# A change to a kernel

A Trainium2 kernel in Tile for eight cores. Each change is traced through the code before it is run; then its result is given, and at the end why.

## The inputs

From the reference program:

~~~python
D_MODEL = 1024
BATCH = 1
SEQ = 512
DEPTH = 2
N_META = 16
N_A_LAYERS = DEPTH // 2
N_B_LAYERS = DEPTH - N_A_LAYERS
POOL_WINDOWS = (2, 4, 8, 16)
POOL_GROUP = D_MODEL // len(POOL_WINDOWS)
SB_HEADS = 16
SB_HEAD_DIM = D_MODEL // SB_HEADS
Q_BLOCK = 128
PEER_HEADS = 8
PEER_N_KEYS = 128
PEER_N_EXPERTS = PEER_N_KEYS * PEER_N_KEYS
PEER_TOPK = 16
PEER_QUERY_DIM = 256
PEER_HALF = PEER_QUERY_DIM // 2
PEER_CHUNK = 16
EPS = 1e-6
kernel_name = "yoco_pool_stickbreak_peer"
_drawn_inputs = setup_float32
def setup_float32(seed: int = 0) -> dict:
    key = jax.random.key(0)
    ks = jax.random.split(key, 16)
    f = jnp.float32
    D = D_MODEL
    nrm = lambda k, shape, s: jax.random.normal(k, shape, f) * s
    return {
        "x": jax.random.normal(ks[0], (BATCH, SEQ, D), f),
        "meta_tokens": nrm(ks[1], (N_META, D), 1.0),
        "norm_mix": 1.0 + nrm(ks[2], (DEPTH, D), 0.02),
        "norm_ffn": 1.0 + nrm(ks[3], (DEPTH, D), 0.02),
        "pool_w": nrm(ks[4], (N_A_LAYERS, len(POOL_WINDOWS), POOL_GROUP, POOL_GROUP), POOL_GROUP ** -0.5),
        "pool_scale": 0.5 + nrm(ks[5], (N_A_LAYERS, D), 0.05),
        "kv_norm": 1.0 + nrm(ks[6], (D,), 0.02),
        "w_kv": nrm(ks[7], (D, 2 * D), D ** -0.5),
        "k_norm": 1.0 + nrm(ks[8], (SB_HEAD_DIM,), 0.02),
        "w_q": nrm(ks[9], (N_B_LAYERS, D, D), D ** -0.5),
        "q_norm": 1.0 + nrm(ks[10], (N_B_LAYERS, SB_HEAD_DIM), 0.02),
        "w_o": nrm(ks[11], (N_B_LAYERS, D, D), D ** -0.5),
        "peer_wq": nrm(ks[12], (DEPTH, D, PEER_HEADS * PEER_QUERY_DIM), D ** -0.5),
        "peer_keys": nrm(ks[13], (DEPTH, PEER_HEADS, 2, PEER_N_KEYS, PEER_HALF), PEER_HALF ** -0.5),
        "peer_u": nrm(ks[14], (DEPTH, PEER_N_EXPERTS, D), D ** -0.5),
        "peer_v": nrm(ks[15], (DEPTH, PEER_N_EXPERTS, D), 0.25),
    }
def setup_float32(seed=0):
    import zlib
    import numpy as np
    out = dict(_drawn_inputs(seed))
    spreads = {}
    factors = {'norm_mix': 2.785, 'kv_norm': 3.449, 'k_norm': 6.424, 'q_norm': 6.15}
    for name, (base, spread) in spreads.items():
        noise = np.random.default_rng([zlib.crc32(name.encode()), seed]).standard_normal(out[name].shape)
        drawn = base * np.exp(spread * noise) if base else spread * noise
        out[name] = __import__('jax').numpy.asarray(drawn.astype(out[name].dtype))
    for name, factor in factors.items():
        out[name] = (out[name] * factor).astype(out[name].dtype)
    return out
def setup_inputs():
    return {k: jnp.asarray(v).astype(jnp.bfloat16) for k, v in setup_float32(0).items()}
~~~

## The kernel

This version passes the check below. Parts that the changes do not touch are left out, as marked.

~~~python
import numpy as np
import ml_dtypes
import concourse.bass as bass
from concourse import mybir
BF = mybir.dt.bfloat16
F32 = mybir.dt.float32
U32 = mybir.dt.uint32
AF = mybir.ActivationFunctionType
OP = mybir.AluOpType
AX = mybir.AxisListType
GROUPS = [list(range(8))]
NEG = -30000.0
EPS = 1e-6
WINDOWS = (2, 4, 8, 16)
ROWN = [16, 8, 5, 4, 3, 2, 2, 2]
NCAND = 50
TIE = 1e-4
def input_shard_spec():
    core = ("core_a", "core_b", "hbm")
    return {
        "peer_u": (None, core, None),
        "peer_v": (None, core, None),
        "w_q": (None, None, core),
    }
def _band_tables():
    band = np.zeros((8, 96, 4, 66), np.float32)
    rc = np.zeros((8, 66, 4), np.float32)
    for r in range(8):
# ... lines 29 to 35 left out
        for c in range(66):
            pos = 16 + 64 * r + c if c < 64 else 2 * r + (c - 64)
            for g, w in enumerate(WINDOWS):
                cnt = min(pos + 1, w)
                for p in range(pos - cnt + 1, pos + 1):
                    band[r, rows[p], g, c] += 1.0
# ... lines 42 to 44 left out
def kernel(tc, ins, outs):
    from contextlib import ExitStack
    with ExitStack() as es:
        _body(tc, ins, outs, es)
def _body(tc, ins, outs, es):
# ... lines 50 to 59 left out
    dr = es.enter_context(tc.tile_pool(name="dr", bufs=2, space=bass.MemoryType.DRAM))
# ... lines 61 to 90 left out
    xin = wk.tile([96, 1024], BF, name="xin", tag="S1")
# ... lines 92 to 95 left out
    xown = wk.tile([66, 1024], BF, name="xown", tag="act")
    nc.sync.dma_start(out=xown[0:64, :], in_=x[0, bass.ds(pid * 64, 64), :])
    nc.sync.dma_start(out=xown[64:66, :], in_=meta[bass.ds(pid * 2, 2), :])
    cbt = consts.tile([128, 640], BF, name="cbt")
# ... lines 100 to 105 left out
    qs = consts.tile([128, 25], F32, name="qs")
    nc.gpsimd.dma_start(out=qs[:], in_=qs_d[:, :])
    qm = consts.tile([16, 49], F32, name="qm")
    nc.gpsimd.dma_start(out=qm[:], in_=qm_d[:, :])
    qsb = consts.tile([128, 17], BF, name="qsb")
    qmb = consts.tile([16, 17], BF, name="qmb")
    nc.gpsimd.tensor_copy(out=qsb[:], in_=qs[:, 0:17])
    nc.gpsimd.tensor_copy(out=qmb[:], in_=qm[:, 0:17])
    band = consts.tile([96, 4, 66], BF, name="band")
    nc.sync.dma_start(out=band[:], in_=band_d[bass.ds(pid, 1), :, :].rearrange("o p (g t) -> (o p) g t", g=4))
    rc = consts.tile([66, 4], F32, name="rc")
    nc.sync.dma_start(out=rc[:], in_=rc_d[bass.ds(pid, 1), :].rearrange("o (t g) -> (o t) g", g=4))
    mhalf = consts.tile([128, 1], F32, name="mhalf")
    nc.vector.memset(mhalf[:], -0.5)
    def bcast(ap1024, rows, name, tag):
        t = consts.tile([rows, 1024], BF, name=name, tag=tag)
        nc.gpsimd.dma_start(out=t[:], in_=ap1024.broadcast_to([rows, 1024]))
        return t
    g_mix0 = bcast(ins["norm_mix"][0:1, :], 96, "g_mix0", "gA")
    pw = wk.tile([128, 4, 2, 256], BF, name="pw", tag="split")
    nc.gpsimd.dma_start(out=pw[:], in_=ins["pool_w"][0].rearrange("g (k p) d -> p g k d", p=128))
    psc = wk.tile([66, 1024], BF, name="psc", tag="S2")
    nc.gpsimd.dma_start(out=psc[:], in_=ins["pool_scale"][0:1, :].broadcast_to([66, 1024]))
    g_ffn0 = bcast(ins["norm_ffn"][0:1, :], 66, "g_ffn0", "gC")
    def load_wq(layer, after=None, lazy=False):
        t = big.tile([128, 8, 2048], BF, name="wq", tag="wq")
        if after is not None:
            nc.gpsimd.tensor_copy(out=t[:, 0, 0:2048:512], in_=after[:, 0:4, 0, 0])
        src = ins["peer_wq"][layer].rearrange("(q d) n -> q d n", d=8)
        kt = wk.tile([128, 16, 128], BF, name="knat", tag="qT")
        nc.sync.dma_start(out=kt[:], in_=ins["peer_keys"][layer].rearrange("h p (m r) c -> (h p m) r c", r=16))
        def part(k):
            nc.sync.dma_start(out=t[:, :, 512 * k:512 * k + 512], in_=src[:, :, 512 * k:512 * k + 512])
        if lazy:
            return t, kt, part
        for k in range(4):
            part(k)
        return t, kt
    def load_v(layer, after=None):
        t = big.tile([128, 16, 1024], BF, name="vw")
        if after is not None:
            nc.gpsimd.tensor_copy(out=t[0:1, 0:16:4, 0:1], in_=after)
        src = ins["peer_v"][layer].rearrange("(i p) d -> p i d", p=128)
        for k in range(0, 16, 4):
            nc.sync.dma_start(out=t[:, k:k + 4, :], in_=src[:, k:k + 4, :])
        return t
    def load_u(layer, lazy=False):
        ut = big.tile([128, 4, 2048, 2], BF, name="ut", tag="ut")
        ut32 = ut[:].rearrange("q b e p -> q b (e p)").bitcast(F32)
        src = ins["peer_u"][layer].rearrange("(e r) (a f) -> a r e f", r=32, a=4)
        blocks = {}
        def part(k):
            t = blocks[k] = un.tile([128, 8, 256], BF, name="unat", tag="unat")
            for a in range(4):
                nc.sync.dma_start(out=t[32 * a:32 * a + 32, :, :], in_=src[a, :, 8 * k:8 * k + 8, :])
        def flip(k):
            t32 = blocks[k][:].rearrange("q e f -> q (e f)").bitcast(F32).rearrange("q (e c b) -> q e b c", e=8, b=4)
            o32 = ut32[:, :, 256 * k:256 * k + 256].rearrange("q b (e r) -> q e b r", e=8)
            for b in range(4):
                nc.vector.transpose(out=o32[:, :, b, :], in_=t32[:, :, b, :])
        if lazy:
            return ut, part, flip
        for k in range(8):
            part(k)
            flip(k)
        return ut
    def transpose_k(kt):
        t = wk.tile([128, 16, 128], BF, name="keysT", tag="keysT")
        tv = t[:].rearrange("c h n -> c (h n)").rearrange("c (q r) -> c r q", r=16)
        for b in range(2):
            p = ps.tile([128, 8, 128], BF, name="ps")
            for k in range(8):
                nc.tensor.transpose(p[:, k, :], kt[:, b * 8 + k, :], identb)
            nc.any.tensor_copy(out=tv[:, b * 8:(b + 1) * 8, :], in_=p[:])
        return t
    def rstd_of(src, rows, junk):
        ss = st.tile([rows, 1], F32, name="ss")
        nc.scalar.activation(junk[:], src, AF.Square, accum_out=ss[:])
        nc.vector.tensor_scalar(ss[:], ss[:], 1.0 / 1024, EPS, OP.mult, OP.add)
        r = st.tile([rows, 1], F32, name="rs")
        nc.gpsimd.tensor_tensor(out=r[:], in0=ss[:], in1=mhalf[0:rows, :], op=OP.pow)
        return r
    def rstd_sum(T, n=2):
        ss = st.tile([T, 1], F32, name="ss")
        nc.vector.reduce_sum(out=ss[:], in_=ssq[0:T, 0:n], axis=AX.X)
        nc.vector.tensor_scalar(ss[:], ss[:], 1.0 / 1024, EPS, OP.mult, OP.add)
        r = st.tile([T, 1], F32, name="rs")
        nc.gpsimd.tensor_tensor(out=r[:], in0=ss[:], in1=mhalf[0:T, :], op=OP.pow)
        return r
    def to_T(hn, T):
        p = ps.tile([128, 8, 128], BF, name="ps")
        for d in range(8):
            nc.tensor.transpose(p[:, d, 0:T], hn[:, d * 128:(d + 1) * 128], identb[0:T, 0:T])
        t = wk.tile([128, 8, T], BF, name="hnT", tag="hnT")
        nc.vector.tensor_copy(out=t[:], in_=p[:, :, 0:T])
        return t
    def allgather(dst, src, pattern="R p k t -> S p R k t"):
        with tc.collective(replica_groups=GROUPS, shared_outs=[dst], sems=1) as cc:
            (recv,) = cc.sems
            inc = cc.remote_dma_broadcast_einops(dst, src, remote_sem=recv, repeat=pattern)
            cc.wait_inc(recv, inc, acquire=[dst])
    def alltoall(dst, src, pattern="R p S f -> S p R f"):
        with tc.collective(replica_groups=GROUPS, shared_outs=[dst], sems=1) as cc:
            (recv,) = cc.sems
            inc = cc.remote_dma_broadcast_einops(dst, src, remote_sem=recv, rearrange=pattern)
            cc.wait_inc(recv, inc, acquire=[dst])
    u0, upart, flip = load_u(0, lazy=True)
    wq0, kn0, wpart = load_wq(0, lazy=True)
    for k in range(4):
        wpart(k)
    for k in range(8):
        upart(k)
    hn0 = wk.tile([96, 1024], BF, name="hn0", tag="hn")
    r0 = rstd_of(xin[:], 96, hn0)
    hf0 = wk.tile([96, 1024], F32, name="hf0", tag="qf")
    scratch = big.tile([96, 2, 1024], BF, name="vw")
    hl0 = scratch[:, 0]
    pooled = wk.tile([128, 2, 8, 66], BF, name="pooled", tag="hnT2")
    h = wk.tile([66, 1024], F32, name="h")
    ssq = wk.tile([66, 4], F32, name="ssq")
    hnj = wk.tile([66, 1024], BF, name="hnj", tag="rr")
    with tc.manual_schedule(engines={mybir.EngineType.PE, mybir.EngineType.DVE, mybir.EngineType.Activation}):
        pb, pm = {}, {}
        for s in range(7):
            if s < 4:
                g = s
                sl = slice(g * 256, g * 256 + 256)
                nc.vector.scalar_tensor_tensor(out=hf0[:, sl], in0=xin[:, sl], scalar=r0[:], in1=g_mix0[:, sl],
                                               op0=OP.mult, op1=OP.mult)
                nc.scalar.copy(hn0[:, sl], hf0[:, sl])
            if 1 <= s < 5:
                g = s - 1
                sl = slice(g * 256, g * 256 + 256)
                nc.vector.tensor_tensor(out=hl0[:, sl], in0=hf0[:, sl], in1=hn0[:, sl], op=OP.subtract)
                pb[g] = ps.tile([128, 2, 66], F32, name="ps")
                for k in range(2):
                    c0 = g * 256 + k * 128
                    nc.tensor.matmul(pb[g][:, k, :], lhsT=hn0[:, c0:c0 + 128], rhs=band[:, g, :], start=True, stop=False)
                    nc.tensor.matmul(pb[g][:, k, :], lhsT=hl0[:, c0:c0 + 128], rhs=band[:, g, :], start=False, stop=True)
                nc.scalar.copy(pooled[:, 0, 2 * g:2 * g + 2, :], pb[g][:])
            if 2 <= s < 6:
                g = s - 2
                nc.vector.tensor_tensor(out=pooled[:, 1, 2 * g:2 * g + 2, :], in0=pb[g][:],
                                        in1=pooled[:, 0, 2 * g:2 * g + 2, :], op=OP.subtract)
                pm[g] = ps.tile([66, 256], F32, name="ps")
                for k in range(4):
                    nc.tensor.matmul(pm[g][:], lhsT=pooled[:, k // 2, 2 * g + k % 2, :], rhs=pw[:, g, k % 2, :],
                                     start=(k == 0), stop=(k == 3))
            if s >= 3:
                g = s - 3
                sl = slice(g * 256, g * 256 + 256)
                tmp = st.tile([66, 256], F32, name="mixs")
                nc.vector.scalar_tensor_tensor(out=tmp[:], in0=pm[g][:], scalar=rc[:, g:g + 1], in1=psc[:, sl],
                                               op0=OP.mult, op1=OP.mult)
                eng = nc.gpsimd if g < 3 else nc.vector
                eng.tensor_tensor(out=h[:, sl], in0=tmp[:], in1=xown[:, sl], op=OP.add)
                nc.scalar.activation(hnj[:, sl], h[:, sl], AF.Square, accum_out=ssq[:, g:g + 1])
    early = transpose_k(kn0)
    todo = list(range(8))
    def turn(layer, n=1):
        for _ in range(n):
            if layer == 0 and todo:
                flip(todo.pop(0))
    def fold_load():
        gl = consts.tile([18, 128], BF, name="gl")
        nc.sync.dma_start(out=gl[0:8, :], in_=ins["norm_mix"][1].rearrange("(k p) -> k p", p=128))
        nc.sync.dma_start(out=gl[8:16, :], in_=ins["kv_norm"].rearrange("(k p) -> k p", p=128))
        for a in range(2):
            nc.sync.dma_start(out=gl[16:17, a * 64:a * 64 + 64], in_=ins["q_norm"][0:1, :])
            nc.sync.dma_start(out=gl[17:18, a * 64:a * 64 + 64], in_=ins["k_norm"][:].unsqueeze(0))
        wqk = wk.tile([128, 2, 8, 128], BF, name="wqk", tag="keysT")
        wva = wk.tile([128, 8, 128], BF, name="wva", tag="hnT2")
        wqa = [wqk[:, 0], wqk[:, 1], wva[:]]
        wkv = ins["w_kv"].rearrange("(k p) c -> p k c", p=128)
        nc.sync.dma_start(out=wqa[0], in_=ins["w_q"][0].rearrange("(k p) c -> p k c", p=128))
        nc.sync.dma_start(out=wqa[1], in_=wkv[:, :, bass.ds(pid * 128, 128)])
        nc.sync.dma_start(out=wqa[2], in_=wkv[:, :, bass.ds(pid * 128 + 1024, 128)])
        return gl, wqa
    def fold(gl, wqa):
        pg = ps.tile([128, 18], BF, name="ps")
        nc.tensor.transpose(pg[:], gl[:], identb[0:18, 0:18])
        gT = consts.tile([128, 18], F32, name="gT")
        nc.vector.tensor_copy(out=gT[:], in_=pg[:])
        gqk = consts.tile([128, 1], F32, name="gqk")
        nc.vector.tensor_tensor(out=gqk[:], in0=gT[:, 16:17], in1=gT[:, 17:18], op=OP.mult)
        for m in range(3):
            gb = gT[:, (0 if m == 0 else 8):(8 if m == 0 else 16)].unsqueeze(2).to_broadcast([128, 8, 128])
            nc.vector.tensor_tensor(out=wqa[m], in0=wqa[m], in1=gb, op=OP.mult)
        return wqa, gqk
    later = {}
    def peer(layer, h, T, wq, knat, utiles, vw, gffn, done):
        NT = 8 * T
        fine = layer == 0
        hn = wk.tile([T, 1024], BF, name="hn", tag="hn")
        r = rstd_sum(T, 4 if fine else 2)
        every = wk.tile([128, 8, 8, T], BF, name="every", tag="every")
        hnT = hnT2 = None
        if fine:
            hf = wk.tile([T, 1024], F32, name="hf", tag="qf")
            hl = scratch[0:T, 1]
            hnT2 = wk.tile([128, 2, 8, T], BF, name="hnT2", tag="hnT2")
            half = lambda x, y: x.rearrange("t (q d) -> t q d", d=8)[:, :, 4 * y:4 * y + 4]
            with tc.manual_schedule(engines={mybir.EngineType.PE, mybir.EngineType.DVE, mybir.EngineType.Activation}):
                p = [ps.tile([128, 8, 128], BF, name="ps") for _ in range(2)]
                def turned(s_, y):
                    src = (hn[:], hl)[s_]
                    for d in range(4 * y, 4 * y + 4):
                        nc.tensor.transpose(p[s_][:, d, 0:T], src[:, d:1024:8], identb[0:T, 0:T])
                for y in range(2):
                    nc.vector.scalar_tensor_tensor(out=half(hf[:], y), in0=half(h[0:T, :], y), scalar=r[:],
                                                   in1=half(gffn[0:T, :], y), op0=OP.mult, op1=OP.mult)
                    nc.scalar.copy(half(hn[:], y), half(hf[:], y))
                    turned(0, y)
                for y in range(2):
                    nc.vector.tensor_tensor(out=half(hl, y), in0=half(hf[:], y), in1=half(hn[:], y), op=OP.subtract)
                    turned(1, y)
                nc.scalar.copy(hnT2[:, 0], p[0][:, :, 0:T])
                nc.vector.tensor_copy(out=hnT2[:, 1], in_=p[1][:, :, 0:T])
            allgather(every[:], hnT2[:, 0])
        else:
            hnT = wk.tile([128, 8, T], BF, name="hnT", tag="hnT")
            nc.vector.scalar_tensor_tensor(out=hn[:], in0=h[0:T, :], scalar=r[:], in1=gffn[0:T, :], op0=OP.mult, op1=OP.mult)
            p = ps.tile([128, 8, 128], BF, name="ps")
# ... lines 329 to 331 left out
            allgather(every[:], hnT[:])
        keysT = early if fine else transpose_k(knat)
        with tc.manual_schedule(engines={mybir.EngineType.PE, mybir.EngineType.DVE, mybir.EngineType.Activation,
                                        mybir.EngineType.SP}):
            experts(layer, h, T, wq, keysT, utiles, vw, hnT, hnT2, every, done)
    def experts(layer, h, T, wq, keysT, utiles, vw, hnT, hnT2, every, done):
        fine = layer == 0
        ut = utiles
        act = wk.tile([128, 16, 8, T], BF, name="act", tag="act")
        wide = T == 64
        umm = {}
        made = []
        def unit():
            z = len(made)
            made.append(z)
            if wide:
                i, hf = z - z % 2, z % 2
                if hf == 0:
                    umm[0] = mm.tile([128, 2, 512], F32, name="mm")
                p = umm[0]
                for k in range(8):
                    nc.tensor.matmul(p[:, hf, :], lhsT=ut[:, k // 2, z * 128:(z + 1) * 128, k % 2],
                                     rhs=every[:, :, k, :], start=(k == 0), stop=(k == 7))
                if hf == 1:
                    nc.scalar.activation(act[:, i:i + 2, :, :].rearrange("j i r t -> j i (r t)"), p[:], AF.Gelu)
                return
            p = mm.tile([128, 2, 512], F32, name="mm")
            for hf in range(2):
                for k in range(8):
                    nc.tensor.matmul(p[:, hf, 0:264], lhsT=ut[:, k // 2, z * 128:(z + 1) * 128, k % 2],
                                     rhs=every[:, hf * 4:hf * 4 + 4, k, :], start=(k == 0), stop=(k == 7))
            nc.scalar.activation(act[:, z, :, :].rearrange("j (f r) t -> j f (r t)", f=2), p[:, :, 0:264], AF.Gelu)
        qT = wk.tile([128, 2, 2, 8, T], BF, name="qT", tag="qT")
        nt = 2 if fine else 1
        NQ = (T + 3) // 4
        sets = [(128, 4)] + ([(16, 1)] if fine else [])
        S = [wk.tile([128, 2, 4, 128], F32, name="S%d" % p_, tag="S%d" % p_) for p_ in (1, 2)]
        S = [[x[:, 0] for x in S], [x[:, 1] for x in S]]
        efs = [wk.tile([128, 4, 128], F32, name="e1f", tag="keysT"), wk.tile([128, 4, 128], F32, name="e2f", tag="qf")]
        es = [wk.tile([128, 2, 4, 128], BF, name="e1", tag="qT"), wk.tile([128, 2, 4, 128], BF, name="e2", tag="hn")]
        V = [[S[0]], [S[1]]]
        EF, EB = [efs], [es]
        if fine:
            mt = wk.tile([16, 1024], F32, name="mt", tag="split")
# ... lines 376 to 381 left out
            qz = wk.tile([128, 2, 2, 136], BF, name="qz")
            nc.gpsimd.memset(qz[:], 0.0)
        def query(p_, hb):
            p = ps.tile([128, 2, T], F32, name="ps")
            for hh in range(2):
                blk = (hb * 2 + hh) * 2 + p_
                for k in range(8 * nt):
                    nc.tensor.matmul(p[:, hh, :], lhsT=wq[:, k // nt, blk * 128:(blk + 1) * 128],
                                     rhs=hnT2[:, k % nt, k // nt, :] if fine else hnT[:, k, :],
                                     start=(k == 0), stop=(k == 8 * nt - 1))
            hs = slice(hb * 2, hb * 2 + 2)
            nc.scalar.copy(qT[:, 0, p_, hs, :], p[:])
            if fine:
                nc.vector.tensor_tensor(out=qT[:, 1, p_, hs, :], in0=p[:], in1=qT[:, 0, p_, hs, :], op=OP.subtract)
        def scores(p_):
            p = ps.tile([128, 4, 128], F32, name="ps")
            for hh in range(4):
                for hg in range(2):
                    hd = hg * 4 + hh
                    for s_ in range(nt):
                        nc.tensor.matmul(p[64 * hg:64 * hg + 64, hh, :], lhsT=qT[:, s_, p_, hd, 0:64],
                                         rhs=keysT[:, hd * 2 + p_, :], start=(s_ == 0), stop=(s_ == nt - 1))
            nc.scalar.copy(S[0][p_], p[:])
            if fine:
                for s_ in range(2):
                    nc.gpsimd.tensor_copy(out=qz[:, s_, p_, :].rearrange("c (h x) -> c h x", x=17)[:, :, 0:9:8],
                                          in_=qT[:, s_, p_, :, 64:66])
                pm = ps.tile([16, 128], F32, name="ps")
                for hd in range(8):
                    for s_ in range(2):
                        nc.tensor.matmul(pm[:], lhsT=qz[:, s_, p_, hd * 16:hd * 16 + 16], rhs=keysT[:, hd * 2 + p_, :],
                                         start=(hd + s_ == 0), stop=(hd + s_ == 8))
                nc.scalar.copy(V[0][1][p_], pm[:].unsqueeze(1))
        for hb in range(4):
            query(1, hb)
            if hb == 3:
                scores(1)
            query(0, hb)
        scores(0)
        turn(layer, 2)
        if fine:
            unit()
            unit()
        def small(shape, name, dt=F32):
            return [wk.tile([R, H] + shape, dt, name="%s%d" % (name, R)) for R, H in sets]
        v1, v2 = small([16], "v1"), small([16], "v2")
        x1, x2 = small([8], "x1", U32), small([8], "x2", U32)
        nm = [wk.tile([R, 2, H], F32, name="nm%d" % R) for R, H in sets]
        vs, xs = (v1, v2), (x1, x2)
        NS = range(len(sets))
        for p_ in (1, 0):
            for g in NS:
                for hd in range(sets[g][1]):
                    nc.vector.max(out=vs[p_][g][:, hd, 0:8], in_=V[0][g][p_][:, hd, :])
                nc.vector.tensor_scalar(nm[g][:, 1 - p_], vs[p_][g][:, :, 0], -1.0, None, OP.mult)
                for hd in range(sets[g][1]):
                    nc.scalar.activation(EF[g][p_][:, hd, :], V[0][g][p_][:, hd, :], AF.Exp, bias=nm[g][:, 1 - p_, hd:hd + 1])
        turn(layer)
        rr = wk.tile([128, NQ, 128], BF, name="rr", tag="rr")
        ed = dr.tile([2, T, 16, 128], BF, name="ed")
        if T % 4:
            nc.gpsimd.memset(rr[:, NQ - 1, :], 0.0)
        def ship(p_):
            ty = 1 - p_
            for g in NS:
                nc.scalar.copy(EB[g][p_][:, 0], EF[g][p_])
                nc.gpsimd.tensor_tensor(out=EB[g][p_][:, 1], in0=EF[g][p_], in1=EB[g][p_][:, 0], op=OP.subtract)
            for hg in range(2):
                nc.sync.dma_start(out=ed[ty, 0:64].rearrange("t (s h) j -> t s h j", s=2)[:, :, 4 * hg:4 * hg + 4, :],
                                  in_=es[p_][64 * hg:64 * hg + 64])
            if fine:
                for t in range(2):
                    nc.sync.dma_start(out=ed[ty, 64 + t].rearrange("(s h) j -> h s j", s=2), in_=mb[8 * t:8 * t + 8, p_])
        def fetch(p_):
            ty = 1 - p_
            for u in range(4):
                n = (T - u + 3) // 4
                sv = ed[ty, u:u + 4 * (n - 1) + 1:4, :, :]
                nc.sync.dma_start(out=rr[ty * 64 + u * 16:ty * 64 + u * 16 + 16, 0:n, :], in_=sv.rearrange("q r j -> r q j"))
        for g in NS:
            for hd in range(sets[g][1]):
                nc.vector.scalar_tensor_tensor(out=EF[g][0][:, hd, :], in0=V[0][g][0][:, hd, :], scalar=v1[g][:, hd, 3:4],
                                               in1=EF[g][0][:, hd, :], op0=OP.is_lt, op1=OP.mult)
        ship(1)
        ship(0)
        fetch(1)
        fetch(0)
        vw = vw(rr)
        if fine:
            unit()
        for p_ in (1, 0):
            for g in NS:
                for hd in range(sets[g][1]):
                    nc.vector.match_replace(out=V[1][g][p_][:, hd, :], in_to_replace=vs[p_][g][:, hd, 0:8],
                                            in_values=V[0][g][p_][:, hd, :], imm_value=-3e38)
            for g in NS:
                for hd in range(sets[g][1]):
                    nc.vector.max(out=vs[p_][g][:, hd, 8:16], in_=V[1][g][p_][:, hd, :])
        turn(layer)
        for _ in range(4 if fine else 5):
            unit()
        cand = small([NCAND], "cand")
        ca, cb = small([NCAND], "ca"), small([NCAND], "cb")
        best = small([24], "best")
        turn(layer)
        off = 0
        for a, n in enumerate(ROWN):
            for g in NS:
                R, H = sets[g]
                nc.vector.tensor_tensor(out=cand[g][:, :, off:off + n], in0=v2[g][:, :, 0:n],
                                        in1=v1[g][:, :, a:a + 1].to_broadcast([R, H, n]), op=OP.add)
            off += n
        for g in NS:
            R, H = sets[g]
            nc.vector.tensor_tensor(out=cand[g][:, :, off:off + 8], in0=v1[g][:, :, 8:16],
                                    in1=v2[g][:, :, 0:1].to_broadcast([R, H, 8]), op=OP.add)
        each = [(g, hd) for g in NS for hd in range(sets[g][1])]
        for step, (src, dst) in enumerate(((cand, ca), (ca, cb), (cb, None))):
            for g, hd in each:
                nc.vector.max(out=best[g][:, hd, 8 * step:8 * step + 8], in_=src[g][:, hd, :])
            if dst is not None:
# ... lines 503 to 506 left out
        pk = [wk.tile([R, 2, 3, H, 4], F32, name="pk%d" % R) for R, H in sets]
        for g in NS:
            R, H = sets[g]
# ... lines 510 to 520 left out
            nc.vector.tensor_tensor(out=pk[g][:, :, 0], in0=pk[g][:, :, 0],
                                    in1=nm[g][:].unsqueeze(3).to_broadcast([R, 2, H, 4]), op=OP.add)
            nc.vector.tensor_scalar(pk[g][:, :, 0], pk[g][:, :, 0], 1.0, None, OP.min)
            nc.scalar.activation(d1[g][:], d1[g][:], AF.Exp)
            nc.scalar.activation(pk[g][:, :, 0:2], pk[g][:, :, 0:2], AF.Exp)
        turn(layer)
        for p_ in (1, 0):
            for g in NS:
                for hd in range(sets[g][1]):
                    nc.vector.max_index(out=xs[p_][g][:, hd, :], in_max=vs[p_][g][:, hd, 0:8], in_values=V[0][g][p_][:, hd, :])
        pkm = [(wk.tile([128, 2, 8, 16], F32, name="pkm", tag="S1"), wk.tile([128, 2, 2, 8, 16], BF, name="pkb", tag="hnT"))]
        if fine:
            pkm.append((wk.tile([16, 2, 32, 4], F32, name="pkm", tag="S2"), wk.tile([16, 2, 2, 32, 4], BF, name="pkb16", tag="hnT2")))
        for g in NS:
            R, H = sets[g]
            for ty, xx in ((0, x1), (1, x2)):
                nc.vector.tensor_copy(out=pk[g][:, ty, 2], in_=xx[g][:, :, 0:4])
            nc.vector.reduce_sum(out=z[g][:], in_=d1[g][:], axis=AX.X)
            nc.vector.reciprocal(out=z[g][:], in_=z[g][:])
            nc.vector.tensor_tensor(out=pk[g][:, :, 1], in0=pk[g][:, :, 1],
                                    in1=z[g][:].unsqueeze(1).unsqueeze(3).to_broadcast([R, 2, H, 4]), op=OP.mult)
            nc.vector.memset(pk[g][:, 1, 1, :, 3:4], 0.0)
            turn(layer, g)
            M, q_ = (8, qs) if g == 0 else (32, qm)
            eng = nc.vector if g == 0 else nc.gpsimd
            mk = q_[:, 17:17 + M].unsqueeze(1).unsqueeze(3)
            eng.tensor_tensor(out=pkm[g][0][:], in0=pk[g][:, :, 0].rearrange("t y h a -> t y (h a)").unsqueeze(2).to_broadcast([R, 2, M, 4 * H]),
                              in1=mk.to_broadcast([R, 2, M, 4 * H]), op=OP.mult)
            for ty in range(2):
                eng.tensor_tensor(out=pkm[g][1][:, ty],
                                  in0=pk[g][:, ty, 1:3].rearrange("t k h a -> t k (h a)").unsqueeze(2).to_broadcast([R, 2, M, 4 * H]),
                                  in1=mk.to_broadcast([R, 2, M, 4 * H]), op=OP.mult)
        pkT = wk.tile([128, 2, 3, NQ], F32, name="pkT")
        def spread():
            pT = ps.tile([128, 6, 20], F32, name="ps")
            for ty in range(2):
                for k in range(3):
                    for g in NS:
                        w = pkm[g][0][:, ty] if k == 0 else pkm[g][1][:, ty, k - 1]
                        m = ((qs, qsb) if g == 0 else (qm, qmb))[k > 0]
                        nc.tensor.matmul(pT[:, 3 * ty + k, 0:NQ], lhsT=w.rearrange("t u m -> t (u m)"), rhs=m[:, 0:NQ],
                                         start=(g == 0), stop=(g == len(sets) - 1))
            nc.vector.tensor_copy(out=pkT[:].rearrange("q y k n -> q (y k) n"), in_=pT[:, :, 0:NQ])
        GG = big.tile([128, 2, 8 * 16 * T], BF, name="GG", tag="wq")
        HT = (0, 32, T)
        gview = [[GG[:, y, 128 * HT[x]:128 * HT[x + 1]].rearrange("j (c i t) -> j c i t", c=8, i=16) for x in range(2)]
                 for y in range(2)]
        Es, DO = {}, {}
        def prep(c):
            n = min(4, NQ - 4 * c)
            for ty in range(2):
                pp = ps.tile([128, 4, 128], F32, name="ps")
                nc.tensor.matmul(pp[:, 0:n, :], lhsT=sel[ty * 64:ty * 64 + 64, :], rhs=rr[ty * 64:ty * 64 + 64, 4 * c:4 * c + n, :],
                                 start=True, stop=True)
                E = ch.tile([128, 4, 128], F32, name="E%d" % ty)
                nc.scalar.copy(E[:, 0:n, :], pp[:, 0:n, :])
                Es[c, ty] = E
        def factors(c):
            n = min(4, NQ - 4 * c)
            for ty in range(2):
                O = ch.tile([128, 4, 128], BF, name="O%d" % ty)
                for q in range(n):
                    qq = 4 * c + q
                    nc.vector.tensor_scalar(O[:, q, :], iota, pkT[:, ty, 2, qq:qq + 1], pkT[:, ty, 1, qq:qq + 1],
                                            OP.is_equal, OP.mult)
                DO[c, ty] = O
            for ty in range(2):
                D = ch.tile([128, 4, 128], BF, name="D%d" % ty)
                for q in range(n):
                    qq = 4 * c + q
                    nc.vector.scalar_tensor_tensor(out=D[:, q, :], in0=Es[c, ty][:, q, :], scalar=pkT[:, ty, 0, qq:qq + 1],
                                                   in1=Es[c, ty][:, q, :], op0=OP.is_ge, op1=OP.mult)
                DO[c, ty] = (D, DO[c, ty])
        def gates(c):
            n = min(4, NQ - 4 * c)
            (D0, O0), (D1, O1) = DO[c, 0], DO[c, 1]
            for u in range(4):
                m = len([q for q in range(n) if (c * 4 + q) * 4 + u < T])
                if m == 0:
                    continue
                up = slice(32 * u, 32 * u + 32)
                pG = ps.tile([128, 4, 128], F32, name="ps")
                for q in range(m):
                    nc.tensor.matmul(pG[:, q, :], lhsT=D0[up, q, :], rhs=O0[up, q, :], start=True, stop=False,
                                     tile_position=(32 * u, 0))
                    nc.tensor.matmul(pG[:, q, :], lhsT=O1[up, q, :], rhs=D1[up, q, :], start=False, stop=True,
                                     tile_position=(32 * u, 0))
                x = 0 if c < 2 else 1
                t0 = c * 16 + u - HT[x]
                nc.scalar.copy(gview[0][x][:, :, :, t0:t0 + 4 * (m - 1) + 1:4].rearrange("j c i t -> j t (c i)"), pG[:, 0:m, :])
        def send(x):
            alltoall(GG[:, 1, 128 * HT[x]:128 * HT[x + 1]].rearrange("j (r f) -> j r f", r=8),
                     GG[:, 0, 128 * HT[x]:128 * HT[x + 1]].rearrange("j (c f) -> j c f", c=8))
        def weigh(x, i):
            nc.vector.tensor_tensor(out=act[:, i:i + 4, :, HT[x]:HT[x + 1]], in0=act[:, i:i + 4, :, HT[x]:HT[x + 1]],
                                    in1=gview[1][x][:, :, i:i + 4, :].rearrange("j r i t -> j i r t"), op=OP.mult)
        NC = (NQ + 3) // 4
        base = 9 if fine else 6
        steps = {base: [spread, lambda: prep(0)]}
        place = [base + 2 + min(c, 3) for c in range(NC)]
        for c in range(NC):
            steps.setdefault(place[c], []).append(
                lambda c=c: (factors(c), prep(c + 1) if c + 1 < NC else None, gates(c)))
            if c == 1:
                steps[place[c]].append(lambda: send(0))
        early = [z for z in range(0, 12, 4)]
        steps[place[3]].append(lambda: send(1))
        steps[place[3]].append(lambda: [weigh(0, i) for i in early])
        for z in range(len(made), 16):
            if z == 12:
                turn(layer)
            unit()
            for f in steps.pop(z, []):
                f()
        for z in sorted(steps):
            for f in steps[z]:
                f()
        weigh(0, 12)
        for i in range(0, 16, 4):
            weigh(1, i)
        if fine:
            later[2] = fold_load()
            later[0] = load_u(1)
        YY = big.tile([128, 2, 4, 8, 2, T], BF, name="YY", tag="wq")
        ys, yr = YY[:, 0], YY[:, 1]
        def values(pc):
            p = [mm.tile([128, 2, 512], F32, name="mm") for _ in range(2)]
            for dd in range(2):
                d = 2 * pc + dd
                for hf in range(1 if wide else 2):
                    for i in range(16):
                        if wide:
                            nc.tensor.matmul(p[dd][:, 0, :], lhsT=vw[:, i, d * 128:(d + 1) * 128],
                                             rhs=act[:, i, :, :], start=(i == 0), stop=(i == 15))
                        else:
                            nc.tensor.matmul(p[dd][:, hf, 0:264], lhsT=vw[:, i, d * 128:(d + 1) * 128],
                                             rhs=act[:, i, hf * 4:hf * 4 + 4, :], start=(i == 0), stop=(i == 15))
                if wide:
                    nc.scalar.copy(ys[:, pc, :, dd, :], p[dd][:, 0, :].rearrange("p (r t) -> p r t", r=8))
                else:
                    for hf in range(2):
                        nc.scalar.copy(ys[:, pc, hf * 4:hf * 4 + 4, dd, :], p[dd][:, hf, 0:264].rearrange("p (r t) -> p r t", r=4))
            alltoall(yr[:, pc].rearrange("p r k t -> p r (k t)"), ys[:, pc].rearrange("p r k t -> p r (k t)"))
        def total(pc):
            p = ps.tile([T, 2, 128], F32, name="ps")
            for dd in range(2):
                for s in range(8):
                    nc.tensor.matmul(p[:, dd, :], lhsT=yr[:, pc, s, dd, :], rhs=identb, start=(s == 0), stop=(s == 7))
            sl = slice(pc * 256, pc * 256 + 256)
            done(pc, sl, p[:].rearrange("t a b -> t (a b)"))
        values(0)
        if fine:
            later[1] = fold(*later[2])
        for pc in range(1, 4):
            values(pc)
            total(pc - 1)
        total(3)
    hn1 = wk.tile([66, 1024], BF, name="hn", tag="hn")
    def add0(pc, sl, p):
        nc.vector.tensor_tensor(out=h[:, sl], in0=h[:, sl], in1=p, op=OP.add)
        nc.scalar.activation(hn1[:, sl], h[:, sl], AF.Square, accum_out=ssq[:, pc:pc + 1])
    peer(0, h, 66, wq0, kn0, u0, lambda rr: load_v(0, rr[64:65, 0:4, 0:1]), g_ffn0, add0)
    wqa, gqk = later[1]
    nc.scalar.preload_act_table_set("natural_log_exp_and_others")
    hn = wk.tile([66, 1024], BF, name="hn", tag="hn")
# ... lines 686 to 688 left out
    every = wk.tile([128, 8, 8, 66], BF, name="every", tag="every")
    allgather(every[:], hnT[:])
    wo = wk.tile([128, 8, 1024], BF, name="wo", tag="act")
# ... lines 692 to 695 left out
    att = wk.tile([128, 2592], BF, name="att", tag="rr")
# ... lines 697 to 699 left out
    vm = wk.tile([16, 128], BF, name="vm")
    qkp = mm.tile([128, 2, 512], F32, name="mm")
    kmp = ps.tile([128, 512], F32, name="ps")
    nrm = wk.tile([128, 1040], F32, name="nrm", tag="S1")
    parts = []
    for wi, p, rf, n, o in ((1, qkp[:, 0, :], lambda k: every[:, :, k, 0:64], 512, 16),
# ... lines 706 to 709 left out
        sq = wk.tile([128, 512], BF, name="qsq", tag=("S2", "hn")[len(parts) % 2])
        nc.scalar.activation(sq[:, 0:n], p, AF.Square)
        p2 = ps.tile([128, 512], F32, name="ps")
        nc.tensor.matmul(p2[:, 0:n], lhsT=blk64, rhs=sq[:, 0:n], start=True, stop=True)
        nc.vector.tensor_scalar(nrm[:, o:o + n], p2[:, 0:n], EPS, None, OP.add)
        parts.append((p, n, o, kTn[:, o:o + n] if wi else qTn, 1.0 if wi else gqk[:]))
    nc.scalar.activation(nrm[:], nrm[:], AF.Ln)
    nc.scalar.activation(nrm[:], nrm[:], AF.Exp, scale=-0.5)
    for p, n, o, dst, gain in parts:
        nc.vector.scalar_tensor_tensor(out=dst, in0=p, scalar=gain, in1=nrm[:, o:o + n], op0=OP.mult, op1=OP.mult)
    for lo_, n, rf in ((16, 512, lambda k: every[:, :, k, 0:64]), (0, 16, lambda k: every[:, :, k, 64:66])):
        p = ps.tile([128, 512], F32, name="ps")
        for k in range(8):
            nc.tensor.matmul(p[:, 0:n], lhsT=wqa[2][:, k, :], rhs=rf(k), start=(k == 0), stop=(k == 7))
        nc.scalar.copy(vT[:, lo_:lo_ + n], p[:, 0:n])
    pv = ps.tile([128, 5, 128], BF, name="ps")
    for b in range(4):
# ... lines 727 to 730 left out
    for b in (3, 2, 1, 0):
        po = ps.tile([128, 128], F32, name="ps")
        for hd in range(2):
# ... lines 734 to 737 left out
            zx = mm.tile([128, 2, 512], F32, name="mm")
# ... lines 739 to 742 left out
            kc = wk.tile([128, 1060], F32, name="kc", tag=("S1", "S2")[alt])
# ... lines 744 to 749 left out
            w = wk.tile([128, 528], BF, name="w", tag=("split", "qf")[alt])
            nc.vector.tensor_tensor(out=w[:, 0:nk], in0=cum[:, 1:nk + 1], in1=cum[:, 0:nk], op=OP.subtract)
            pw_ = ps.tile([128, 5, 128], BF, name="ps")
            wT = st.tile([128, 5, 128], BF, name="wT", tag="wT")
# ... lines 754 to 762 left out
    orc = wk.tile([128, 8, 64], BF, name="orc")
    alltoall(orc[:], oT.rearrange("p (s t) -> p s t", s=8))
    hn1 = wk.tile([66, 1024], BF, name="hn", tag="hn")
    for hf in range(2):
        p = ps.tile([64, 512], F32, name="ps")
        sl = slice(hf * 512, hf * 512 + 512)
        for k in range(8):
            nc.tensor.matmul(p[:], lhsT=orc[:, k, :], rhs=wo[:, k, sl], start=(k == 0), stop=(k == 7))
        nc.vector.tensor_tensor(out=h[0:64, sl], in0=h[0:64, sl], in1=p[:], op=OP.add)
        nc.scalar.activation(hn1[0:64, sl], h[0:64, sl], AF.Square, accum_out=ssq[0:64, hf:hf + 1])
    g_ffn1 = bcast(ins["norm_ffn"][1:2, :], 66, "g_ffn1", "gA")
    allh = big.tile([64, 4, 8, 256], BF, name="allh", tag="ut")
    ho = wk.tile([64, 4, 256], BF, name="ho", tag="S2")
    def add1(pc, sl, p):
        nc.vector.tensor_tensor(out=ho[:, pc, :], in0=h[0:64, sl], in1=p, op=OP.add)
        allgather(allh[:, pc], ho[:, pc, :], "R p f -> S p R f")
        nc.sync.dma_start(out=out[0, :, sl].rearrange("(r t) d -> t r d", t=64), in_=allh[:, pc])
    peer(1, h, 64, wq1, kn1, later[0], lambda rr: v1_, g_ffn1, add1)
~~~

## The check

Each version is built for the chip and then run in the instruction-level simulator with its race detector on. The run must end, and the outputs must be finite and agree with the reference within bounds. A version can fail by a data race, a semaphore race, a deadlock, NaN or inf, wrong values, a read of memory that it has not written, or a refusal by the build. The simulator fills memory that was never written with NaN and refuses most reads of bytes that still belong to an earlier tile. Tile gives a tile its slot at its first write; tiles of one tag take their slots in the order in which the code first writes them, while other ready work may be reordered; a deadlock over slots is found when the kernel is built. The race detector takes semaphore waits and drains, with what follows from them, as order. Queue order serves between TensorE's matmuls and transposes, except in the row-tile case below; on another engine it does not order a compute instruction's write after an earlier compute instruction's read, whatever the distance. It also counts as data races, when nothing orders them, two engines on one PSUM bank and 32-partition quadrant, reads included; two matmuls from different row tiles of one tiling mode into one bank and quadrant; and two Pool instructions in which different Q7 cores both read or both write the same 16 partitions, the cores being counted from each operand's start partition. A wait on an engine's compute instruction covers its earlier compute instructions. Most reads of SBUF or PSUM bytes last written under another tensor's name are refused, padding included.

## Change 1, to the kernel above

~~~diff
--- before.py
+++ after.py
@@ -213,7 +213,7 @@
     wq0, kn0, wpart = load_wq(0, lazy=True)
     for k in range(4):
         wpart(k)
-    for k in range(8):
+    for k in range(3):
         upart(k)
     hn0 = wk.tile([96, 1024], BF, name="hn0", tag="hn")
     r0 = rstd_of(xin[:], 96, hn0)
@@ -265,7 +265,10 @@
     def turn(layer, n=1):
         for _ in range(n):
             if layer == 0 and todo:
-                flip(todo.pop(0))
+                k = todo.pop(0)
+                flip(k)
+                if k + 3 < 8:
+                    upart(k + 3)
     def fold_load():
         gl = consts.tile([18, 128], BF, name="gl")
         nc.sync.dma_start(out=gl[0:8, :], in_=ins["norm_mix"][1].rearrange("(k p) -> k p", p=128))
@@ -412,16 +415,6 @@
                         nc.tensor.matmul(pm[:], lhsT=qz[:, s_, p_, hd * 16:hd * 16 + 16], rhs=keysT[:, hd * 2 + p_, :],
                                          start=(hd + s_ == 0), stop=(hd + s_ == 8))
                 nc.scalar.copy(V[0][1][p_], pm[:].unsqueeze(1))
-        for hb in range(4):
-            query(1, hb)
-            if hb == 3:
-                scores(1)
-            query(0, hb)
-        scores(0)
-        turn(layer, 2)
-        if fine:
-            unit()
-            unit()
         def small(shape, name, dt=F32):
             return [wk.tile([R, H] + shape, dt, name="%s%d" % (name, R)) for R, H in sets]
         v1, v2 = small([16], "v1"), small([16], "v2")
@@ -429,14 +422,15 @@
         nm = [wk.tile([R, 2, H], F32, name="nm%d" % R) for R, H in sets]
         vs, xs = (v1, v2), (x1, x2)
         NS = range(len(sets))
-        for p_ in (1, 0):
+        def maxes(p_):
             for g in NS:
                 for hd in range(sets[g][1]):
                     nc.vector.max(out=vs[p_][g][:, hd, 0:8], in_=V[0][g][p_][:, hd, :])
                 nc.vector.tensor_scalar(nm[g][:, 1 - p_], vs[p_][g][:, :, 0], -1.0, None, OP.mult)
+        def exps(p_):
+            for g in NS:
                 for hd in range(sets[g][1]):
                     nc.scalar.activation(EF[g][p_][:, hd, :], V[0][g][p_][:, hd, :], AF.Exp, bias=nm[g][:, 1 - p_, hd:hd + 1])
-        turn(layer)
         rr = wk.tile([128, NQ, 128], BF, name="rr", tag="rr")
         ed = dr.tile([2, T, 16, 128], BF, name="ed")
         if T % 4:
@@ -458,16 +452,32 @@
                 n = (T - u + 3) // 4
                 sv = ed[ty, u:u + 4 * (n - 1) + 1:4, :, :]
                 nc.sync.dma_start(out=rr[ty * 64 + u * 16:ty * 64 + u * 16 + 16, 0:n, :], in_=sv.rearrange("q r j -> r q j"))
+        for hb in range(4):
+            query(1, hb)
+        scores(1)
+        query(0, 0)
+        maxes(1)
+        query(0, 1)
+        turn(layer)
+        query(0, 2)
+        turn(layer)
+        exps(1)
+        query(0, 3)
+        scores(0)
+        turn(layer)
+        ship(1)
+        unit()
+        maxes(0)
+        exps(0)
         for g in NS:
             for hd in range(sets[g][1]):
                 nc.vector.scalar_tensor_tensor(out=EF[g][0][:, hd, :], in0=V[0][g][0][:, hd, :], scalar=v1[g][:, hd, 3:4],
                                                in1=EF[g][0][:, hd, :], op0=OP.is_lt, op1=OP.mult)
-        ship(1)
         ship(0)
         fetch(1)
         fetch(0)
         vw = vw(rr)
-        if fine:
+        for _ in range(5 if fine else 4):
             unit()
         for p_ in (1, 0):
             for g in NS:
@@ -478,12 +488,9 @@
                 for hd in range(sets[g][1]):
                     nc.vector.max(out=vs[p_][g][:, hd, 8:16], in_=V[1][g][p_][:, hd, :])
         turn(layer)
-        for _ in range(4 if fine else 5):
-            unit()
         cand = small([NCAND], "cand")
         ca, cb = small([NCAND], "ca"), small([NCAND], "cb")
         best = small([24], "best")
-        turn(layer)
         off = 0
         for a, n in enumerate(ROWN):
             for g in NS:
@@ -540,7 +547,6 @@
             nc.vector.tensor_tensor(out=pk[g][:, :, 1], in0=pk[g][:, :, 1],
                                     in1=z[g][:].unsqueeze(1).unsqueeze(3).to_broadcast([R, 2, H, 4]), op=OP.mult)
             nc.vector.memset(pk[g][:, 1, 1, :, 3:4], 0.0)
-            turn(layer, g)
             M, q_ = (8, qs) if g == 0 else (32, qm)
             eng = nc.vector if g == 0 else nc.gpsimd
             mk = q_[:, 17:17 + M].unsqueeze(1).unsqueeze(3)
@@ -615,9 +621,9 @@
             nc.vector.tensor_tensor(out=act[:, i:i + 4, :, HT[x]:HT[x + 1]], in0=act[:, i:i + 4, :, HT[x]:HT[x + 1]],
                                     in1=gview[1][x][:, :, i:i + 4, :].rearrange("j r i t -> j i r t"), op=OP.mult)
         NC = (NQ + 3) // 4
-        base = 9 if fine else 6
+        base = 10 if fine else 6
         steps = {base: [spread, lambda: prep(0)]}
-        place = [base + 2 + min(c, 3) for c in range(NC)]
+        place = [base + (1 if fine else 2) + min(c, 3) for c in range(NC)]
         for c in range(NC):
             steps.setdefault(place[c], []).append(
                 lambda c=c: (factors(c), prep(c + 1) if c + 1 < NC else None, gates(c)))
@@ -627,9 +633,9 @@
         steps[place[3]].append(lambda: send(1))
         steps[place[3]].append(lambda: [weigh(0, i) for i in early])
         for z in range(len(made), 16):
-            if z == 12:
+            unit()
+            if z >= base and z % 2 == 0:
                 turn(layer)
-            unit()
             for f in steps.pop(z, []):
                 f()
         for z in sorted(steps):
@@ -645,21 +651,16 @@
         ys, yr = YY[:, 0], YY[:, 1]
         def values(pc):
             p = [mm.tile([128, 2, 512], F32, name="mm") for _ in range(2)]
+            n = [8 * (HT[x + 1] - HT[x]) for x in range(2)]
+            for x in range(2):
+                for dd in range(2):
+                    d = 2 * pc + dd
+                    for i in range(16):
+                        nc.tensor.matmul(p[dd][:, x, 0:n[x]], lhsT=vw[:, i, d * 128:(d + 1) * 128],
+                                         rhs=act[:, i, :, HT[x]:HT[x + 1]], start=(i == 0), stop=(i == 15))
             for dd in range(2):
-                d = 2 * pc + dd
-                for hf in range(1 if wide else 2):
-                    for i in range(16):
-                        if wide:
-                            nc.tensor.matmul(p[dd][:, 0, :], lhsT=vw[:, i, d * 128:(d + 1) * 128],
-                                             rhs=act[:, i, :, :], start=(i == 0), stop=(i == 15))
-                        else:
-                            nc.tensor.matmul(p[dd][:, hf, 0:264], lhsT=vw[:, i, d * 128:(d + 1) * 128],
-                                             rhs=act[:, i, hf * 4:hf * 4 + 4, :], start=(i == 0), stop=(i == 15))
-                if wide:
-                    nc.scalar.copy(ys[:, pc, :, dd, :], p[dd][:, 0, :].rearrange("p (r t) -> p r t", r=8))
-                else:
-                    for hf in range(2):
-                        nc.scalar.copy(ys[:, pc, hf * 4:hf * 4 + 4, dd, :], p[dd][:, hf, 0:264].rearrange("p (r t) -> p r t", r=4))
+                for x in range(2):
+                    nc.scalar.copy(ys[:, pc, :, dd, HT[x]:HT[x + 1]], p[dd][:, x, 0:n[x]].rearrange("p (r t) -> p r t", r=8))
             alltoall(yr[:, pc].rearrange("p r k t -> p r (k t)"), ys[:, pc].rearrange("p r k t -> p r (k t)"))
         def total(pc):
             p = ps.tile([T, 2, 128], F32, name="ps")
~~~

### Trace

1. Diff in order.
- Prefetch: `upart` runs for k=0..2 instead of 0..7 (pool `un`, tag `unat`).
- `turn`: after `flip(k)` it also issues `upart(k + 3)`.
- Query section: removed from its place and re-emitted after `fetch` is defined. `maxes` and `exps` are split, and three single turns are interleaved.
- `ship(1)` goes before `maxes(0)`. Units there are 1, then 5 (fine) or 4.
- Two later turns and `turn(layer, g)` are removed.
- `base` becomes 10 for layer 0, and `place` offset 1. The unit loop calls `unit()` first, then turns on even z from base.
- `values` splits by token half x instead of rank half, on `mm` banks and `ys`.

2. Prefetch and slots. Does every `flip` have its block? `blocks` is filled for 0,1,2. Flip 0 issues part 3, flip 1 part 4, flip 2 part 5, flip 3 part 6, flip 4 part 7. The condition `k + 3 < 8` stops the rest. Flip 5 finds part 5, already issued. A new part needs a `unat` slot, which at most waits on an earlier flip, already traced. The bufs of `un` are left out, but with three blocks outstanding the pressure is below the former eight. No cycle follows.

3. Query order. `query(1, 0..3)` then `scores(1)` reads `qT[:, s_, 1, ...]` for all eight heads, all written. `query(0, 0..3)` precedes `scores(0)`. `maxes(1)` reads `V[0][g][1]`, written by `scores(1)`. `exps(1)` reads `nm[g][:, 0]`, written by `maxes(1)`. Each read has its writer ahead.

4. Tags. `exps(1)` first writes `e2f` (tag `qf`), whose earlier holder `hf` was last read before `experts`. `ship(1)` writes `e2` (tag `hn`); `hn` was last read by the transposes. `e1f` takes `keysT`, the keys' slot, only in `exps(0)`, after `scores(0)` has issued its reads. `e1` takes `qT` in `ship(0)`, after both `scores`. Slot waits point backwards in every case. The lines defining `mt`'s views are left out; the g=1 accesses keep the same per-p_ order.

5. `ship(1)` before the `is_lt` masking: that masking touches only `EF[g][0]`, and `ship(1)` reads `EF[g][1]`. The shipped values are unchanged. `ed` and `rr` are still written by `ship` and then `fetch`.

6. `values`. For T=66, `HT = (0, 32, T)` gives n = [256, 272]; for T=64, [256, 256]. `p[dd][:, x, 0:n[x]]` keeps each group in its own 2 KiB bank, 1088 bytes at most. The rhs `act[:, i, :, HT[x]:HT[x + 1]]` is 8 x 32 or 8 x 34, matching n. The copy back `(r t)` with r=8 covers t 0..31 and 32..T-1 for every rank. All of `ys[:, pc, :, dd, :]` is written before `alltoall`. As the Trainium skill's PSUM page puts it, accumulation start clears bits over a whole bank, so two groups in different banks do not disturb one another. Closed.

7. Which unit needs which flip? `flip(k)` writes `ut32[:, :, 256 * k:256 * k + 256]`, so expert columns 256k to 256k+255. `unit` reads `ut[:, k // 2, z * 128:(z + 1) * 128, k % 2]`. Units 2k and 2k+1 therefore need flip k.

8. Layer 0, early trips. Turns after `query(0, 1)`, after `query(0, 2)` and after `scores(0)` give flips 0,1,2, covering units 0..5. The first `unit()` is unit 0. `for _ in range(5 if fine else 4)` makes units 1..5; unit 5 reads columns 640..767, and flip 2 wrote 512..767. Covered exactly.

9. Middle. The turn kept after the second maxima is flip 3 (columns 768..1023). The turn kept before `max_index` is flip 4 (1024..1279). The one above `off = 0` and `turn(layer, g)` are gone. Six units are made, five flips done, columns 0..1279 written. Two short stretches here are left out. The old printed turns count 2+1+1+1+1+0+1+1 = 8, exactly `list(range(8))`, and the new printed ones 3+1+1+3 = 8, so the printed schedule needs no hidden turn.

10. Unit loop, `range(6, 16)`. z=6,7 use flip 3; z=8,9 use flip 4. At z=10 the body is now
`unit()`
`if z >= base and z % 2 == 0: turn(layer)`.
Unit 10 reads columns 1280..1407, which belong to flip 5. Flip 5 is traced only by the turn after it. At z=11, flip 5 is in place. At z=12, unit 12 reads 1536..1663 before flip 6; at z=14, unit 14 reads 1792..1919 before flip 7. The old loop called `turn` first, and by z=10 it had seven flips.

11. Can scheduling rescue unit 10? The section is a manual schedule for PE and DVE, and dependencies follow trace order. The later `nc.vector.transpose` becomes a write after unit 10's read, so it is held behind it. The matmul is never made to wait for that write. Nothing else writes these columns: `ut` is written only through `ut32`. The read therefore meets bytes never written under this tile, on every schedule. It is not a race, since the flip is ordered after the read.

12. Remaining loop places. Layer 1 starts at z=5 and its `ut` is fully built by `load_u(1)`, so it is unaffected. `weigh(0, i)` for i=0,4,8 reads act up to 11: layer 1 does so at z=11 after `unit()` has closed its pair, layer 0 at z=14. `prep(0)` at step 10 comes before `factors(0)` at 11. Both hold.

13. Weighing. The certain fault is unit 10 of layer 0 reading `ut` before `flip(5)`, followed by the same at 12 and 14. It comes before any output. NaN would be its consequence if the read were let through, so an unwritten read ranks first and NaN second. The only doubt is a turn in the left-out lines, which the exact counts of eight speak against. The forecast is a refused read of memory that was never written.

Verdict before the run: it reads memory that it has not written, or goes out of bounds (chance of passing: 7 in 100).

### Result

The version read memory that it had not written, or went out of bounds.

~~~text
concourse.bass_interp.WorkerFailure: Worker process crashed during simulation: 1 (exit code 1), 2 (exit code 1), 3 (exit code 1), 4 (exit code 1), 5 (exit code 1), 6 (exit code 1), 7 (exit code 1), 8 (exit code 1)
Worker 1 raised RuntimeError: Attempt to read data for sbuf tensor ut_153 (id: 20) accessed memory that's uninitialized
(The other workers' errors are in this exception's `raised`, and on stderr.)
~~~

## Trying a fix

Steps 10 and 11 found this: the message's uninitialized SBUF tensor `ut_153` (id 20), reported by worker 1, is layer 0's `ut`, read by unit 10 before `flip(5)`. Turning before `unit()` in that loop also mends units 12 and 14 and keeps the prefetch.

~~~diff
--- before.py
+++ after.py
@@ -634,7 +634,7 @@
         steps[place[3]].append(lambda: [weigh(0, i) for i in early])
         for z in range(len(made), 16):
-            unit()
             if z >= base and z % 2 == 0:
                 turn(layer)
+            unit()
             for f in steps.pop(z, []):
                 f()
~~~

Flips 5, 6 and 7 now precede units 10, 12 and 14, so every unit reads written columns; the printed turns still total eight. Their blocks were requested at flips 2, 3 and 4, so no wait closes a cycle, and no space is added. Layer 1 ignores the turns. A second fault could lie behind the first, in the moved query section, the changed slot order or left-out lines, but its printed dependencies all point backwards. Chance of passing: 83 in 100.

The patched version passed the check.

The message names only the tensor; the layer and the unit come from the code. The pass bears this out, since the patch does nothing but put the turns at z=10, 12 and 14 before their units. It does not show each move needed alone, and the patched version was not run on a chip. The patch cures the fault and keeps the prefetch. A turn after each preceding odd unit, at z=9, 11 and 13, would serve as well.

## Why change 1 failed

The check's rule on reads of unwritten memory decides the case: a write traced after a read cannot supply it. Before the change, the printed turns put seven flips ahead of unit 10, and the loop called the eighth before unit 12, so every unit's columns were written first. A chip would be harmed too, since the matmul would use whatever those bytes held as expert weights.

The trace in hindsight. The forecast was right. Step 10 decided it, with the counts of steps 8 and 9 behind it, and step 11 closed the question of rescue by scheduling.

One detail of step 4 is false and harmless: in layer 0 the last read of `hn` is not a transpose but the vector subtract that forms `hl`, which is also traced before `ship(1)`.

Step 2 rested partly on the left-out bufs of `un`. Step 9 inferred from the count of eight that the left-out stretches hold no turn; the result agrees. Step 4 left `mt`'s views open, and the patched version's pass settles that for the check.

The failing run stopped at its first bad read, so it did not show the repeats at units 12 and 14.

To carry over. When a change moves calls that fill a tile in pieces relative to the calls that read it, tabulate for each reader which piece it needs and how many have been written by then. Include the order of the two calls inside one loop body.
